# A change to a kernel

A Trainium2 kernel in raw Bass. Each change is traced through the code before it is run; then its result is given, and at the end why.

## The inputs

From the reference program:

~~~python
D_MODEL = 1024
BATCH = 1
SEQ = 4096
DEPTH = 1
DEC_BATCH = 1
DEC_SEQ = 64
PAST_LEN = 4096
CHUNK = 64
RET_HEADS = 4
RET_DK = D_MODEL // 8
RET_DV = D_MODEL // 8
RET_WIDTH = RET_HEADS * RET_DV
ATT_HEAD_DIM = 64
ATT_Q_HEADS = (D_MODEL // 2) // ATT_HEAD_DIM
ATT_KV_HEADS = 2
ATT_GROUP = ATT_Q_HEADS // ATT_KV_HEADS
ATT_WIDTH = ATT_Q_HEADS * ATT_HEAD_DIM
WINDOW = 128
MIX_WIDTH = RET_WIDTH + ATT_WIDTH
IN_WIDTH = (2 * RET_HEADS * RET_DK + RET_HEADS * RET_DV + RET_WIDTH
            + ATT_WIDTH + 2 * ATT_KV_HEADS * ATT_HEAD_DIM + ATT_WIDTH)
ROPE_BASE = 10000.0
NORM_EPS = 1e-6
GN_EPS = 1e-5
kernel_name = "hymba_retention_swa_sink_stream_step"
_drawn_inputs = setup_inputs
def setup_inputs(seed: int = 0) -> dict:
    key = jax.random.key(seed)
    ks = jax.random.split(key, 16)
    f = jnp.float32
    D = D_MODEL
    x_prompt = jax.random.normal(ks[0], (BATCH, SEQ, D), f)
    x_sample = jax.random.normal(ks[1], (DEC_BATCH, DEC_SEQ, D), f)
    c_prompt = jax.random.normal(ks[2], (BATCH, D), f)
    c_sample = jax.random.normal(ks[3], (DEC_BATCH, D), f)
    state_ret = 0.5 * jax.random.normal(ks[4], (DEPTH, DEC_BATCH, RET_HEADS, RET_DK, RET_DV), f)
    cache_k = jax.random.normal(ks[5], (DEPTH, DEC_BATCH, WINDOW, ATT_KV_HEADS, ATT_HEAD_DIM), f)
    cache_v = jax.random.normal(ks[6], (DEPTH, DEC_BATCH, WINDOW, ATT_KV_HEADS, ATT_HEAD_DIM), f)
    norm_g = 1.0 + 0.02 * jax.random.normal(ks[7], (DEPTH, D), f)
    w_ada = 0.5 * jax.random.normal(ks[8], (DEPTH, D, 3 * D), f) * D ** -0.5
    b_ada = 0.01 * jax.random.normal(ks[9], (DEPTH, 3 * D), f)
    w_in = jax.random.normal(ks[10], (DEPTH, D, IN_WIDTH), f) * D ** -0.5
    sink = 0.5 * jax.random.normal(ks[11], (DEPTH, ATT_Q_HEADS), f)
    w_out = jax.random.normal(ks[12], (DEPTH, MIX_WIDTH, D), f) * MIX_WIDTH ** -0.5
    final_g = 1.0 + 0.02 * jax.random.normal(ks[13], (D,), f)
    return {"x_prompt": x_prompt, "x_sample": x_sample, "c_prompt": c_prompt, "c_sample": c_sample,
            "state_ret": state_ret, "cache_k": cache_k, "cache_v": cache_v,
            "norm_g": norm_g, "w_ada": w_ada, "b_ada": b_ada, "w_in": w_in, "sink": sink,
            "w_out": w_out, "final_g": final_g}
def setup_inputs(seed=0):
    import zlib
    import numpy as np
    out = dict(_drawn_inputs(seed))
    spreads = {}
    factors = {'sink': 38.765, 'final_g': 7.524}
    for name, (base, spread) in spreads.items():
        noise = np.random.default_rng([zlib.crc32(name.encode()), seed]).standard_normal(out[name].shape)
        drawn = base * np.exp(spread * noise) if base else spread * noise
        out[name] = __import__('jax').numpy.asarray(drawn.astype(out[name].dtype))
    for name, factor in factors.items():
        out[name] = (out[name] * factor).astype(out[name].dtype)
    return out
~~~

## The kernel

This version passes the check below. Parts that the changes do not touch are left out, as marked.

~~~python
import itertools
from contextlib import ExitStack
import concourse.bass as bass
from concourse import mybir
F32 = mybir.dt.float32
F32R = mybir.dt.float32r
ALU = mybir.AluOpType
ACT = mybir.ActivationFunctionType
P = 128
D = 1024
KC = D // P
SEQ = 4096
NT = SEQ // P
SAMPLE = NT
HALF = P // 2
COLS = 512
# ... lines 17 to 28 left out
def build_program(nc, x_prompt, x_sample, c_prompt, c_sample, state_ret, cache_k, cache_v, norm_g, w_ada,
# ... lines 30 to 34 left out
    with ctx:
# ... lines 36 to 41 left out
        hf = sb("hf", [P, KC, P])
# ... lines 43 to 105 left out
        v_prev = sb("v_prev", [P, P])
        a_gates = [sb(f"a_gate{u}", [P, COLS]) for u in range(2)]
        g_t = sb("g_t", [P, 4, 4, 32])
        yr_in = sb("yr_in", [P, COLS])
        yr_f = sb("yr_f", [P, 4, P])
# ... lines 111 to 113 left out
        out_gate = sb("out_gate", [P, D])
# ... lines 115 to 129 left out
        hf_flat = hf[:, 0:4, :].rearrange("p k r -> p (k r)")
        hhs, hls = [hh0, hh1], [hl0, hl1]
        stages = [stage01[:, 0], stage01[:, 1], stage23[:, 0], stage23[:, 1]]
        bank = [ctx.enter_context(nc.psum_tensor(f"bank{i}", [P, COLS], F32)) for i in range(8)]
# ... lines 134 to 136 left out
        qv_b, kg_b, out0_b, out1_b = bank[0:4]
# ... lines 138 to 159 left out
        fixed_loaded, out_tab_loaded, last_yr_loaded, hb_loaded, yr_loaded, cache_loaded, newer_loaded, older_v_loaded, kv_out = (
            sem(n) for n in ("fixed_loaded", "out_tab_loaded", "last_yr_loaded", "hb_loaded", "yr_loaded", "cache_loaded", "newer_loaded",
                             "older_v_loaded", "kv_out"))
# ... lines 163 to 171 left out
        sb_ready, max_done, bias_done, sarg_done, exp_done, pt_done, pv_ready = (
            sem(n) for n in ("sb_ready", "max_done", "bias_done", "sarg_done", "exp_done", "pt_done", "pv_ready"))
        ag_tanh, ag_done, den_done, rden_done, gate_scaled, gate_turned, ya_done, ya_hi, ya_lo = (
            sem(n) for n in ("ag_tanh", "ag_done", "den_done", "rden_done", "gate_scaled", "gate_turned", "ya_done",
                             "ya_hi", "ya_lo"))
        yr_turned, first_masked = sem("yr_turned"), sem("first_masked")
# ... lines 178 to 180 left out
        yr_hi, yr_split, o0_ready, o1_ready, o0_read, o1_read, x0_added, x1_added = (
            sem(n) for n in ("yr_hi", "yr_split", "o0_ready", "o1_ready", "o0_read", "o1_read", "x0_added", "x1_added"))
# ... lines 183 to 185 left out
        def wait(eng, s, value):
            if not (isinstance(value, int) and value <= 0):
                eng.wait_ge(s, value)
# ... lines 189 to 197 left out
        w_ada_k = w_ada.rearrange("(p k) n -> p k n", k=KC)
        pieces = [("ada", w_ada_k[:, k, 0:2 * D]) for k in range(KC)]
# ... lines 200 to 252 left out
        def split_lo(dve, n):
            dve.wait_ge(w_hi_done, split_no[n] + 1)
            nc.vector.tensor_tensor(part_of(n, True), stage_view(n), part_of(n, False).bitcast(F32),
                                    ALU.subtract).then_inc(w_lo_done, 1)
        FIRST_W, FIRST_GATE = KC, KC + 8
        B_KV, B_Q, B_GATE, B_OUT, B_OUT_LATE = N_EARLY, N_EARLY + 1, N_EARLY + 3, N_EARLY + 5, N_EARLY + 7
        def phase_tiles(eng, slot, last, lead=1):
            for t in range(2 * lead):
                slot(t // 2, t % 2)
            with eng.Fori(lead, NT // 2 - 1) as i:
                slot(i, 0)
                slot(i, 1)
            for t in range(NT - 2, last + 1):
# ... lines 266 to 274 left out
        def y_of(i, t):
            return (hh0, hl0) if static(i) and t == SAMPLE else (yh, yl)
        def key_slots(ak, u):
            return ak[:, 0:3:2, :] if u else ak[:, 1:2, :]
        def window(ak, rows, u, c):
            first = P * u + HALF * c
            return ak[rows, :, :].rearrange("p s r -> p (s r)")[:, first:first + 3 * HALF]
        def pair_of(aq, half):
            return aq[:, 2 * half:2 * half + 2, :].rearrange("p c (t l r) -> p (c t) l r", t=2, l=2)
        def quarter(cols, b):
            return cols[32 * b:32 * (b + 1)]
        def queries_f(half):
            return aqk_f[:, :, 2 * half:2 * half + 2, :]
        def weighed(i, t, c):
            second = kg_b if static(i) and t == SAMPLE else out0_b
            return (second if c else qv_b)[:, 0:KV]
        def ag_bank(i, t):
            return out0_b if static(i) and t == 0 else kg_b
        def static(i):
            return isinstance(i, int)
        def pe_turns(i, t):
            return static(i) and t in (0, SAMPLE)
        @block.sync
        def _(sp):
            for c, src in enumerate((c_prompt, c_sample)):
                sp.dma_start(c_in[:, c, :], src.rearrange("b (p k) -> (b p) k", k=KC)).then_inc(c_loaded, 16)
# ... lines 301 to 305 left out
            for j in range(4):
                sp.dma_start(bias_rows[32 * j:32 * j + 2, :],
                             b_ada[:, j * COLS:(j + 1) * COLS].partition_broadcast(2)).then_inc(mod_loaded, 16)
# ... lines 309 to 319 left out
            sp.dma_start(qdec[:, :], qdec_tab.partition_broadcast(P)).then_inc(tab_loaded, 16)
# ... lines 321 to 323 left out
            def load_blocks(dst, src, loaded):
                for j in range(4):
                    sp.dma_start(dst[32 * j:32 * (j + 1), :].rearrange("r (k i c) -> r k i c", i=4, c=32),
                                 src.rearrange("(i r) (k j c) -> r k i j c", r=32, j=4, c=32)[:, :, :, j, :]
                                 ).then_inc(loaded, 16)
            def slot(i, u):
                t = 2 * i + u
                if static(i) and t == SAMPLE:
# ... lines 332 to 335 left out
                    sp.dma_start(hf[:, :, :].rearrange("p k r -> p (k r)"), h_dram[0]).then_inc(hb_loaded, 16)
# ... lines 337 to 339 left out
                if static(i) and t == 0:
# ... lines 341 to 343 left out
                    sp.dma_start(h_dram[0], hf[:, :, :].rearrange("p k r -> p (k r)")).then_inc(h_stored, 16)
# ... lines 345 to 347 left out
                if not static(i) or 1 <= t < SAMPLE:
                    wait(sp, xn_stored, 16 * t)
                    wait(sp, kt_done, t)
                    load_blocks(xp, xn_dram[t + 1], xp_loaded)
                if not pe_turns(i, t) and (not static(i) or t < SAMPLE):
# ... lines 353 to 355 left out
                    load_blocks(q_row, q_dram[t], q_loaded)
                if static(i) and t + 2 == SAMPLE:
                    sp.wait_ge(b_set, 1)
                    sp.dma_start(xt0[HALF:P, :], x_sample).then_inc(x_loaded, 16)
                if not static(i) or t + 1 <= SAMPLE:
                    wait(sp, h_done, t + 2)
                    sp.dma_start(h_dram[t + 1], hf[:, :, :].rearrange("p k r -> p (k r)")).then_inc(h_stored, 16)
                    wait(sp, zk_read, t + 1)
                    sp.dma_start(rope[:, :], rope_tab[t + 1]).then_inc(rope_loaded, 16)
                if static(i) and t == SAMPLE + 1:
                    sp.wait_ge(b_split, 1)
                    sp.dma_start(hf[:, :, :].rearrange("p k r -> p (k r)"), h_dram[1]).then_inc(hb_loaded, 16)
                if not static(i) or t >= 1:
                    wait(sp, yr_done, t)
                    sp.dma_start(yr_dram[t - 1], r_out[:, :]).then_inc(yr_stored, 16)
                if not pe_turns(i, t) and (not static(i) or t < SAMPLE):
# ... lines 372 to 375 left out
                    load_blocks(k_in, k_dram[t], k_loaded)
                if static(i) and t < 4:
                    load_piece(sp, FIRST_GATE + t)
                if static(i) and t == 0:
                    for j in range(2):
                        sp.dma_start(bias_rows[32 * j:32 * j + 2, :],
                                     b_ada[:, 2 * D + j * COLS:2 * D + (j + 1) * COLS].partition_broadcast(2)
                                     ).then_inc(b_rows_loaded, 16)
                if static(i) and t == 4:
                    sp.wait_ge(gate_rows, 1)
                    for j in range(2):
                        sp.dma_start(gate_dram[:, j * COLS:(j + 1) * COLS], bias_rows[32 * j:32 * j + 2, :]
# ... lines 388 to 390 left out
                if static(i) and t == NT - 2:
                    load_piece(sp, B_Q + 1)
                if static(i) and t == SAMPLE:
                    sp.wait_ge(state_done, NT)
# ... lines 395 to 398 left out
            sp.wait_ge(state_done, NT + 1)
# ... lines 400 to 404 left out
            def aqk_out(i, u):
# ... lines 406 to 411 left out
                if static(i) and t in (NT - 1, SAMPLE):
                    k_new, v_new = (k_prompt, v_prompt) if t == NT - 1 else (k_sample, v_sample)
                    sp.dma_start(k_new.rearrange("p (b c) -> p b c", b=4), key_rows(slice(0, P))).then_inc(kv_out, 16)
                    sp.dma_start(v_new, v_rows[u][:, :]).then_inc(kv_out, 16)
            def aqk_in(i, u):
                t = 2 * i + u
                wait(sp, aqk_stored, 4 * 16 * (t + 1))
                if static(i) and t in (NT - 1, SAMPLE):
                    sp.wait_ge(kv_out, 32 * (t - NT + 2))
# ... lines 421 to 429 left out
            sp.dma_start(sinks, sink.partition_broadcast(P)).then_inc(fixed_loaded, 16)
            aqk_in(0, 0)
            sp.wait_ge(gate_stored, 32)
            sp.dma_start(out_gate[:, :], gate_dram[0:1, :].partition_broadcast(P)).then_inc(out_tab_loaded, 16)
            sp.dma_start(fin_g[:, :], final_g.partition_broadcast(P)).then_inc(out_tab_loaded, 16)
            load_blocks(yr_in, yr_dram[0], yr_loaded)
            def slot_b(i, u):
                t = 2 * i + u
                front = not static(i) or 1 <= t <= SAMPLE
                mid = not static(i) or 1 <= t <= SAMPLE + 1
                prev = (i + (u - 1) // 2, (u + 1) % 2)
                if not static(i) or 1 <= t < SAMPLE:
                    wait(sp, b_split, t + 1)
                    sp.dma_start(hf[:, :, :].rearrange("p k r -> p (k r)"), h_dram[t + 1]).then_inc(hb_loaded, 16)
                if static(i) and t == SAMPLE:
                    sp.wait_ge(qk_turned, t)
                    sp.dma_start(key_rows(slice(0, HALF)), cache_k[HALF:P, :].rearrange("p (b c) -> p b c", b=4)
# ... lines 447 to 452 stand in the diff
                        store_blocks(p_dram[2 * (t - 1) + half], p_in[:, half], p_stored[half])
                    p_back(*prev, 0)
                if front:
                    aqk_out(i, u)
                if mid:
                    p_back(*prev, 1)
                    wait(sp, gate_scaled, t)
# ... lines 460 to 480 stand in the diff
                    wait(sp, y_stored[1 - u], 16 * (i - 1 + u))
                    if static(i) and t - 1 == SAMPLE:
                        sp.wait_ge(b_set, 3)
                        sp.dma_start(xts[1 - u][HALF:P, :], x_sample).then_inc(xb_loaded[1 - u], 16)
                    else:
                        sp.dma_start(xts[1 - u][:, :], x_prompt[bass.ts(t - 1, P), :]).then_inc(xb_loaded[1 - u], 16)
                if static(i) and t == 3:
                    for again in range(2):
                        for b in range(4):
                            sp.dma_start(old_keys[32 * b:32 * (b + 1), 2 * 32 * again:2 * 32 * (again + 1)]
# ... lines 491 to 500 stand in the diff
            sp.wait_ge(y_stored[1], 16 * (NT // 2))
            sp.wait_ge(state_out, 32)
        @block.gpsimd
        def _(pool):
# ... lines 505 to 518 left out
            def slot(i, u):
# ... lines 520 to 528 left out
                if static(i) and t == NT - 2:
                    pool.wait_ge(xn_done, NT)
                    nc.gpsimd.memset(xt0[0:HALF, :], 0.0).then_inc(b_set, 1)
# ... lines 532 to 537 left out
            nc.gpsimd.memset(v_prev[:, :], 0.0).then_inc(b_set, 1)
            def slot_b(i, u):
# ... lines 540 to 548 left out
                if static(i) and t == SAMPLE + 1:
                    pool.wait_ge(y_stored[0], 16 * (NT // 2))
                    nc.gpsimd.memset(xt0[0:HALF, :], 0.0).then_inc(b_set, 1)
                if not static(i) or 1 <= t < SAMPLE:
                    wait(pool, pv_ready, t)
                    nc.gpsimd.tensor_tensor(v_prev[:, :], v_rows[1 - u][:, :], zero.to_broadcast([P, P]),
# ... lines 555 to 557 left out
        def _(act):
# ... lines 559 to 567 left out
            def modulate(i, u, sample=False, chunks=range(KC)):
# ... lines 569 to 575 left out
                c, lo = (1, HALF) if sample else (0, 0)
                if sample:
                    nc.scalar.activation(hf[:, :, 0:HALF], heads(xn[:, :], KC)[:, :, 0:HALF], ACT.Copy)
                for k in chunks:
# ... lines 580 to 584 left out
                    last = nc.scalar.activation(hf[:, k, lo:P], src, ACT.Identity, bias=h_shift[:, k, c:c + 1],
                                                scale=h_scale[:, k, c:c + 1])
                last.then_inc(h_done, 1)
            def split_hb(i, u):
# ... lines 589 to 596 left out
                nc.scalar.activation(h_of(i, t)[0][:, :, :], hf[:, :, :], ACT.Copy).then_inc(bh_hi, 1)
            def slot(i, u):
                t = 2 * i + u
                front = not static(i) or t <= SAMPLE
                back = not static(i) or t >= 1
# ... lines 602 to 609 left out
                if static(i) and t == NT - 2:
# ... lines 611 to 633 left out
            modulate(0, 0, chunks=range(KC // 2, KC))
# ... lines 635 to 641 left out
            def softmax(i, u, half):
                t = 2 * i + u
                n = 2 * t + half + 1
                wait(act, bias_done, n)
                wait(act, pt_done, n - 2)
                p_out = p_in[:, half].rearrange("p b (g k c) -> p b g k c", g=2, k=3)
                for g in range(2):
                    scores_g = s_banks[2 * half + g]
                    for c in range(2):
                        m = 4 * half + 2 * g + c
                        whole, part = 2 * c * P, P + c * HALF
                        nc.scalar.activation(p_out[:, :, g, 2 * c, :],
                                             scores_g[:, whole:whole + P].rearrange("p (b c) -> p b c", b=4), ACT.Exp,
                                             bias=s_bias[:, m:m + 1], scale=SCORE_SCALE, accum_out=sums[:, m, 0:1])
                        nc.scalar.activation(p_out[:, 2 * c:2 * c + 2, g, 1, :],
                                             scores_g[:, part:part + HALF].rearrange("p (b c) -> p b c", b=2), ACT.Exp,
                                             bias=s_bias[:, m:m + 1], scale=SCORE_SCALE, accum_out=sums[:, m, 1:2])
                wait(act, sarg_done, n)
                nc.scalar.activation(sums[:, 4 * half:4 * half + 4, 2], sink_arg[:, 4 * half:4 * half + 4],
                                     ACT.Exp).then_inc(exp_done, 1)
            def slot_b(i, u):
                t = 2 * i + u
                front = not static(i) or t <= SAMPLE
                mid = not static(i) or 1 <= t <= SAMPLE + 1
                back = not static(i) or 2 <= t <= SAMPLE + 2
                prev = (i + (u - 1) // 2, (u + 1) % 2)
                def kv_rows_out():
# ... lines 669 to 671 left out
                    rows = slice(HALF if static(i) and t == SAMPLE else 0, P)
                    nc.scalar.activation(key_rows(rows), kg_b[rows, 0:P].rearrange("p (b c) -> p b c", b=4), ACT.Copy)
                    nc.scalar.activation(v_rows[u][rows, :], kg_b[rows, P:2 * P], ACT.Copy).then_inc(kv_done, 1)
                def aq_rows_out():
                    wait(act, zb_ready, 3 * t + 2)
                    for g in range(2):
# ... lines 678 to 684 stand in the diff
                    nc.scalar.activation(squares[:, 0:COLS], xr[:, 0:COLS], ACT.Square, scale=D ** -0.5, accum_out=ssq[:, 0:1]).then_inc(fsq0_done, 1)
# ... lines 686 to 691 stand in the diff
                        act.wait_ge(zb_ready, 3 * 2)
                    wait(act, o1_ready, t - 2)
                    nc.scalar.activation(y_of(i, t - 2)[0][:, 4:8, :].rearrange("p j (i r) -> p j i r", i=4),
# ... lines 695 to 705 stand in the diff
                    if static(i) and t == 0:
                        split_hb(0, 1)
                    wait(act, zb_ready, 3 * t + 3)
                    wait(act, gate_turned, t - 1)
                    for g in range(2):
# ... lines 711 to 731 left out
        def _(dve):
# ... lines 733 to 749 left out
            def split_h(i, u):
# ... lines 751 to 753 left out
                V.tensor_copy(hhs[u][:, :, :], hf[:, :, :]).then_inc(hi_done, 1)
                wait(dve, hi_done, t + 1)
                V.tensor_tensor(hls[u][:, :, :], hf[:, :, :], hhs[u][:, :, :].bitcast(F32), ALU.subtract).then_inc(lo_done, 1)
            def split_hb(i, u):
                t = 2 * i + u
                wait(dve, bh_hi, t + 1)
                V.tensor_tensor(h_of(i, t)[1][:, :, :], hf[:, :, :], h_of(i, t)[0][:, :, :].bitcast(F32),
                                ALU.subtract).then_inc(b_split, 1)
# ... lines 762 to 771 left out
            def slot(i, u):
                t = 2 * i + u
                front = not static(i) or t <= SAMPLE
                back = not static(i) or t >= 1
# ... lines 776 to 783 left out
                if back:
# ... lines 785 to 801 left out
                if back:
# ... lines 803 to 820 left out
                if back:
                    wait(dve, gn_rstd_done, t)
                    wait(dve, yr_stored, 16 * (t - 1))
                    for h in range(RH):
                        cols = slice(h * DK, (h + 1) * DK)
                        last = V.tensor_scalar(r_out[:, cols], out_b[:, cols], gn_mv[:, h, 0:1], gn_rstd[:, h:h + 1],
                                               ALU.subtract, ALU.mult)
# ... lines 828 to 850 left out
                if static(i) and t == NT - 2:
# ... lines 852 to 854 left out
                if static(i) and t == 0:
                    dve.wait_ge(state_loaded, 16)
                    for h in range(RH):
                        V.tensor_scalar(state_s[:, h * DK:(h + 1) * DK], state_s[:, h * DK:(h + 1) * DK],
                                        GAMMA[h] ** -HALF, None, ALU.mult)
# ... lines 860 to 871 left out
                if static(i) and t == 4:
                    dve.wait_ge(ada_used, KC + 4)
# ... lines 874 to 879 left out
            dve.wait_ge(ada_used, KC)
# ... lines 881 to 883 left out
            turned = upd_b[:, :].rearrange("p (b r) -> p b r", b=4)
            for j in range(2):
                V.tensor_copy(h_shift[:, 4 * j:4 * j + 4, :], turned[:, :, 32 * j:32 * j + 2]).then_inc(mod_rows_out, 1)
            for j in range(2):
                norm_col = turned[:, :, 64 + 32 * j + 2:64 + 32 * j + 3]
                V.tensor_copy(g_col[:, 4 * j:4 * j + 4].unsqueeze(2), norm_col).then_inc(mod_rows_out, 1)
            dve.wait_ge(mod_rows_out, 5)
            for j in range(2):
                last = V.scalar_tensor_tensor(h_scale[:, 4 * j:4 * j + 4, :], turned[:, :, 64 + 32 * j:64 + 32 * j + 2], 1.0,
# ... lines 893 to 897 left out
            for k in range(KC // 2):
                last = V.tensor_scalar(hf[:, k, :], xb0[:, k * P:(k + 1) * P], h_scale[:, k, 0:1],
                                       h_shift[:, k, 0:1], ALU.mult, ALU.add)
            last.then_inc(h_front, 1)
            front = slice(0, KC // 2)
            dve.wait_ge(h_front, 1)
            V.tensor_copy(hh0[:, front, :], hf[:, front, :]).then_inc(hi_front, 1)
            dve.wait_ge(hi_front, 1)
            V.tensor_tensor(hl0[:, front, :], hf[:, front, :], hh0[:, front, :].bitcast(F32), ALU.subtract).then_inc(lo_front, 1)
            back = slice(KC // 2, KC)
            dve.wait_ge(h_done, 1)
            V.tensor_copy(hh0[:, back, :], hf[:, back, :]).then_inc(hi_done, 1)
            dve.wait_ge(hi_done, 1)
            V.tensor_tensor(hl0[:, back, :], hf[:, back, :], hh0[:, back, :].bitcast(F32), ALU.subtract).then_inc(lo_done, 1)
# ... lines 912 to 918 left out
            def row_max(i, u, half):
                t = 2 * i + u
                n = 2 * t + half + 1
                wait(dve, sb_ready, n)
                wait(dve, sarg_done, n - 1)
                for g in range(2):
                    if static(i) and t == 0:
                        for outside in (slice(0, P), slice(3 * HALF, 4 * HALF)):
                            V.tensor_scalar(s_banks[2 * half + g][:, outside], s_banks[2 * half + g][:, outside], 0.0, MASKED,
                                            ALU.mult, ALU.add).then_inc(first_masked, 1)
                        dve.wait_ge(first_masked, 4 * half + 2 * g + 2)
                    m = 4 * half + 2 * g
                    last = V.tensor_reduce(s_max[:, m:m + 2], s_banks[2 * half + g][:, 0:6 * HALF].rearrange("p (c k) -> p c k", c=2),
                                           mybir.AxisListType.X, ALU.max)
                last.then_inc(max_done, 1)
                hs = slice(4 * half, 4 * half + 4)
                wait(dve, max_done, n)
                wait(dve, exp_done, n - 2)
                V.scalar_tensor_tensor(s_bias[:, hs], s_max[:, hs], -SCORE_SCALE, neg_sink[:, hs], ALU.mult,
                                       ALU.min).then_inc(bias_done, 1)
                wait(dve, bias_done, n)
                V.tensor_tensor(sink_arg[:, hs], s_bias[:, hs], neg_sink[:, hs], ALU.subtract).then_inc(sarg_done, 1)
            def turn_p(i, u, half):
                t = 2 * i + u
                wait(dve, p_loaded[half], 16 * (t + 1))
                wait(dve, pv_ready, t)
                V.transpose(s_row[:, half].rearrange("p b n -> p (b n)"),
                            p_in[:, half].rearrange("p b n -> p (b n)")).then_inc(pt_done, 1)
            def split_yr(i, u):
                t = 2 * i + u
                last_one = static(i) and t == SAMPLE
                if last_one:
                    dve.wait_ge(last_yr_loaded, 4 * 16)
# ... lines 952 to 969 stand in the diff
                mid = not static(i) or 1 <= t <= SAMPLE + 1
                back = not static(i) or 2 <= t <= SAMPLE + 2
                prev = (i + (u - 1) // 2, (u + 1) % 2)
                nxt = (i + (u + 1) // 2, (u + 1) % 2)
# ... lines 974 to 982 left out
                if back:
                    wait(dve, pv_ready, t - 1)
                    wait(dve, gate_turned, t - 1)
                    for c in range(2):
# ... lines 987 to 993 stand in the diff
                    wait(dve, ya_hi, t - 1)
                    wait(dve, o1_ready, t - 2)
                    y_hi, y_lo = y_of(i, t - 2)
# ... lines 997 to 1009 stand in the diff
                    V.tensor_reduce(den, sums, mybir.AxisListType.X, ALU.add).then_inc(den_done, 1)
                    wait(dve, den_done, t)
                    for c, b, l in itertools.product(range(2), repeat=3):
                        last = V.reciprocal(quarter(rden, 2 * c + b).rearrange("p (h l g) -> p h l g", h=2, l=2)[:, :, l, :],
# ... lines 1014 to 1016 left out
                    wait(dve, ag_done, t)
# ... lines 1018 to 1024 left out
                if front:
# ... lines 1026 to 1030 left out
                    last.then_inc(ag_done, 1)
                if mid:
                    turn_p(*prev, 0)
                if not static(i) or 2 <= t + 1 <= SAMPLE:
                    split_hb(*nxt)
                if mid:
                    turn_p(*prev, 1)
# ... lines 1038 to 1040 left out
                if static(i) and t == NT - 1:
                    dve.wait_ge(cache_loaded, 8 * 16)
                    V.transpose(old_keys_t, old_keys).then_inc(old_turned, 1)
                if front:
# ... lines 1045 to 1050 left out
                    for half in range(2):
                        V.tensor_tensor(pair_of(aq_l, half), queries_f(half), pair_of(aq_h, half).bitcast(F32), ALU.subtract)
                    if static(i) and t == SAMPLE:
                        dve.wait_ge(old_turned, 1)
                        V.tensor_tensor(ak_l[:, 0, :], old_keys_t, ak_h[:, 0, :].bitcast(F32), ALU.subtract)
                    V.tensor_tensor(key_slots(ak_l, u).rearrange("p s (i r) -> p s i r", i=4),
                                    aqk_f[:, :, 4, :].unsqueeze(1).to_broadcast([P, 1 + u, 4, 32]),
                                    key_slots(ak_h, u).rearrange("p s (i r) -> p s i r", i=4).bitcast(F32),
                                    ALU.subtract).then_inc(qk_lo, 1)
                def turn_gate():
                    wait(dve, g_loaded, 16 * t)
                    wait(dve, ya_lo, t - 1)
                    wait(dve, ya_hi, t - 1)
                    V.transpose(g_t[:, :, :, :].rearrange("p i j r -> p (i j r)"), a_gates[1 - u][:, :]).then_inc(gate_turned, 1)
                if mid and not back:
                    turn_gate()
                if back:
                    if static(i) and t in (2, SAMPLE + 2):
                        dve.wait_ge(out_tab_loaded, 32 if t == 2 else 48)
                    xr = xts[u]
                    wait(dve, o0_ready, t - 1)
                    wait(dve, x1_added, t - 2)
                    wait(dve, yr_split, t - 1)
                    V.tensor_tensor(o_part, out0_b[:, :], out_gate[:, 0:COLS], ALU.mult).then_inc(o0_read, 1)
# ... lines 1075 to 1087 stand in the diff
            mm = nc.tensor.matmul
            def dense(out, xh, xl, weights, part=(0, 1, 2), chunks=range(KC), first=True, last=True):
                w_hi, w_lo = weights
                passes = [(xh, w_hi), (xh, w_lo), (xl, w_hi)]
                for n in part:
                    a, b = passes[n]
                    for k in chunks:
                        ins = mm(out, a[:, k, :], b[:, k, :], start=first and n == part[0] and k == chunks[0],
                                 stop=last and n == part[-1] and k == chunks[-1])
                return ins
            def group(g):
                return wh[:, g], wl[:, g]
            def transpose_x(t):
                pe.wait_ge(xn_done, t + 1)
                for k in range(KC):
# ... lines 1103 to 1107 left out
            for k in range(KC):
# ... lines 1109 to 1111 left out
                for j in range(4):
                    last = mm(out_b[32 * j:32 * j + 32, :], c_wide[:, k, :], stages[slot_of[k]][:, j * COLS:(j + 1) * COLS],
                              start=k == 0, stop=k == KC - 1, tile_position=(0, 32 * j))
# ... lines 1115 to 1119 left out
            def dense_first(out, g):
                if g == 0:
                    pe.wait_ge(w_hi_done, 1)
                    pe.wait_ge(hi_front, 1)
                    dense(out, hh0, hl0, group(0), part=(0,), chunks=range(4), last=False)
                    pe.wait_ge(lo_front, 1)
                    dense(out, hh0, hl0, group(0), part=(2,), chunks=range(4), first=False, last=False)
                    pe.wait_ge(w_hi_done, 2)
                    pe.wait_ge(hi_done, 1)
                    dense(out, hh0, hl0, group(0), part=(0,), chunks=range(4, 8), first=False, last=False)
                    pe.wait_ge(lo_done, 1)
                    dense(out, hh0, hl0, group(0), part=(2,), chunks=range(4, 8), first=False, last=False)
                    pe.wait_ge(w_lo_done, 2)
                    return dense(out, hh0, hl0, group(0), part=(1,), first=False)
                pe.wait_ge(w_hi_done, 2 * g + 2)
                dense(out, hh0, hl0, group(g), part=(0,), last=False)
                pe.wait_ge(lo_done, 1)
                dense(out, hh0, hl0, group(g), part=(2,), first=False, last=False)
                pe.wait_ge(w_lo_done, 2 * g + 2)
                return dense(out, hh0, hl0, group(g), part=(1,), first=False)
            def dense_kv(i, u):
# ... lines 1141 to 1145 left out
                else:
                    wait(pe, ag_done, t)
                dense(kg_b[:, 0:KV], *h_of(i, t), (wkvh, wkvl)).then_inc(zb_ready, 1)
            def slot(i, u):
                t = 2 * i + u
                front = not static(i) or t <= SAMPLE
                back = not static(i) or t >= 1
                first = static(i) and t == 0
                h_hi, h_lo = hhs[u], hls[u]
                if front:
                    if first:
                        dense_first(za0[:, :], 0).then_inc(za_ready, 1)
                    else:
                        wait(pe, lo_done, t + 1)
                        wait(pe, v_done, t)
                        dense(za0[:, :], h_hi, h_lo, group(0)).then_inc(za_ready, 1)
                if back:
# ... lines 1163 to 1183 left out
                if static(i) and t == SAMPLE + 1:
# ... lines 1185 to 1187 left out
                    dense(qv_b[:, :], hh0, hl0, group(0)).then_inc(zb_ready, 1)
                    pe.wait_ge(w_lo_done, split_no[B_OUT - 1] + 1)
                    dense(ag_bank(0, 0)[:, :], hh0, hl0, group(1)).then_inc(zb_ready, 1)
                if first:
                    transpose_x(1)
                if front:
                    wait(pe, rg_done, t)
                    if first:
                        dense_first(za1[:, :], 1).then_inc(za_ready, 1)
                    else:
                        dense(za1[:, :], h_hi, h_lo, group(1)).then_inc(za_ready, 1)
# ... lines 1199 to 1206 left out
                    if first:
                        dense_first(za0[:, :], 2).then_inc(za_ready, 1)
                    else:
                        dense(za0[:, :], h_hi, h_lo, group(2)).then_inc(za_ready, 1)
                if front:
                    wait(pe, zk_read, t + 1)
                    early, late = ((0, 2), (1,)) if first else ((0, 1), (2,))
                    if first:
                        pe.wait_ge(w_hi_done, 8)
                    dense(za1[:, :], h_hi, h_lo, group(3), part=early, last=False)
# ... lines 1217 to 1222 left out
                    if first:
                        pe.wait_ge(w_lo_done, 8)
                    dense(za1[:, :], h_hi, h_lo, group(3), part=late, first=False).then_inc(za_ready, 1)
# ... lines 1226 to 1236 left out
            def scores(i, u):
                t = 2 * i + u
                if static(i) and t == 0:
                    pe.wait_ge(b_set, 2)
                wait(pe, qk_hi, t + 1)
                wait(pe, qk_lo, t + 1)
                for half in range(2):
                    wait(pe, exp_done, 2 * (t - 1) + half + 1)
                    for c in range(2):
                        for n, (q, k) in enumerate(((aq_h, ak_h), (aq_h, ak_l), (aq_l, ak_h))):
                            for g in range(2):
                                rows = slice(g * HD, (g + 1) * HD)
                                last = mm(s_banks[2 * half + g][:, c * 3 * HALF:(c + 1) * 3 * HALF],
                                          q[rows, 2 * half + c, :],
                                          window(k, rows, u, c), start=n == 0, stop=n == 2, tile_position=(g * HD, 0))
                    last.then_inc(sb_ready, 1)
            def weigh(i, u):
                t = 2 * i + u
                if static(i) and t == SAMPLE:
                    pe.wait_ge(older_v_loaded, 32)
                    pe.wait_ge(newer_loaded, 32)
                else:
                    wait(pe, v_shifted, t)
                wait(pe, kv_done, t + 1)
                wait(pe, ag_done, t + 1)
                wait(pe, o0_read, t)
                wait(pe, pt_done, 2 * t + 2)
                p_t = s_row[:, :, :, :].rearrange("p h i (g k r) -> p (h i) g k r", g=2, k=3)
                for c in range(2):
                    v = v_rows[u] if c else v_prev
                    for g in range(2):
                        cols = slice(g * HD, (g + 1) * HD)
                        mm(weighed(i, t, c)[cols, :], v[:, cols], p_t[:, :, g, 2 * c, :], start=True, stop=False,
                           tile_position=(0, g * HD))
                for g in range(2):
                    cols = slice(g * HD, (g + 1) * HD)
                    for c in range(2):
                        rows = slice(c * HALF, (c + 1) * HALF)
                        v = v_prev if c else v_rows[u]
                        last = mm(weighed(i, t, c)[cols, :], v[rows, cols], p_t[rows, :, g, 1, :], start=False, stop=True,
                                  tile_position=(c * HALF, g * HD))
                last.then_inc(pv_ready, 1)
            def slot_b(i, u):
                t = 2 * i + u
                front = not static(i) or 1 <= t <= SAMPLE
                mid = not static(i) or 1 <= t <= SAMPLE + 1
# ... lines 1283 to 1289 stand in the diff
                    if static(i) and t == 2:
                        weigh(0, 0)
                    if early:
                        scores(*prev)
                    wait(pe, ya_done, t - 1)
                    wait(pe, aq_done, t)
                    dense(qv_b[:, :], *h_of(i, t), group(0)).then_inc(zb_ready, 1)
                    wait(pe, kv_done, t + 1)
                    dense(kg_b[:, :], *h_of(i, t), group(1)).then_inc(zb_ready, 1)
                if back:
# ... lines 1300 to 1322 stand in the diff
                        wait(pe, ya_done, t - 1)
                    weigh(*prev)
            phase_tiles(pe, slot_b, SAMPLE + 2, lead=2)
def tables():
    import numpy as np
    f = np.float32
    inv = f(1) / np.power(10000.0, (np.arange(0, DK, 2, dtype=f) / f(DK)).astype(np.float64)).astype(f)
    row = np.arange((NT + 1) * P).astype(f)
    row[SAMPLE * P + HALF:] = SEQ + np.arange(HALF)
    ang = (row[:, None] * inv[None, :]).astype(np.float64)
    cos, sin = np.cos(ang), np.sin(ang)
    rope = np.concatenate([cos, -sin, sin], axis=1).astype(f).reshape(NT + 1, P, 192)
# ... lines 1335 to 1341 left out
_OUTS = [("y_prompt", (SEQ, D), (1, SEQ, D)), ("y_sample", (HALF, D), (1, HALF, D)),
# ... lines 1343 to 1345 left out
_SHAPES = {"x_prompt": (SEQ, D), "x_sample": (HALF, D), "c_prompt": (1, D), "c_sample": (1, D),
           "state_ret": (RH, DK, DK), "cache_k": (P, P), "cache_v": (P, P), "norm_g": (1, D), "w_ada": (D, 3 * D),
           "b_ada": (1, 3 * D), "w_in": (D, IN_W), "sink": (1, QH), "w_out": (D, D), "final_g": (1, D)}
def kernel(**inputs):
# ... lines 1350 to 1361 left out
    args.append(nc.dram_tensor("xn_scratch", (NT + 1, P, D), F32, kind="Internal").ap())
    args.append(nc.dram_tensor("q_scratch", (NT + 1, P, COLS), F32, kind="Internal").ap())
    args.append(nc.dram_tensor("k_scratch", (NT + 1, P, COLS), F32, kind="Internal").ap())
    args.append(nc.dram_tensor("aqk_scratch", (NT + 1, P, 4 * 160), F32, kind="Internal").ap())
    args.append(nc.dram_tensor("p_scratch", (2 * (NT + 1), P, 4 * 3 * HALF), F32, kind="Internal").ap())
    args.append(nc.dram_tensor("g_scratch", (NT + 1, P, COLS), F32, kind="Internal").ap())
    args.append(nc.dram_tensor("h_scratch", (NT + 1, P, D), F32, kind="Internal").ap())
    args.append(nc.dram_tensor("yr_scratch", (NT + 1, P, COLS), F32, kind="Internal").ap())
# ... lines 1370 to 1373 left out
~~~

## The check

Each version is built for the chip and then run in the instruction-level simulator with its race detector on. The run must end, and the outputs must be finite and agree with the reference within bounds. A version can fail by a data race, a semaphore race, a deadlock, NaN or inf, wrong values, a read of memory that it has not written, or a refusal by the build. The simulator fills memory that was never written with NaN and refuses most reads of bytes that still belong to an earlier tile.

## Change 1, to the kernel above

~~~diff
--- before.py
+++ after.py
@@ -447,6 +447,10 @@
                                  ).then_inc(newer_loaded, 16)
                     sp.wait_ge(v_shifted, t - 1)
                     sp.dma_start(v_rows[u][0:HALF, :], cache_v[HALF:P, :]).then_inc(newer_loaded, 16)
+                if static(i) and t == SAMPLE + 1:
+                    sp.wait_ge(pv_ready, t - 1)
+                    for again in range(2):
+                        sp.dma_start(v_prev[HALF * again:HALF * (again + 1), :], cache_v[0:HALF, :]).then_inc(older_v_loaded, 16)
                 if mid:
                     for half in range(2):
                         wait(sp, exp_done, 2 * (t - 1) + half + 1)
@@ -460,21 +464,21 @@
                     store_blocks(g_dram[t - 1], a_gates[1 - u][:, :].rearrange("p (b n) -> p b n", b=4), g_stored)
                 if front:
                     aqk_in(i, u)
+                if static(i) and t == SAMPLE + 2:
+                    sp.wait_ge(o1_read, NT)
+                    sp.dma_start(out_gate[:, :], gate_dram[1:2, :].partition_broadcast(P)).then_inc(out_tab_loaded, 16)
                 if not static(i) or t >= 3:
                     wait(sp, fin_done, t - 2)
                     if static(i) and t - 3 == SAMPLE:
                         sp.dma_start(y_sample, xts[1 - u][HALF:P, :]).then_inc(y_stored[1 - u], 16)
                     else:
                         sp.dma_start(y_prompt[bass.ts(t - 3, P), :], xts[1 - u][:, :]).then_inc(y_stored[1 - u], 16)
-                if static(i) and t == SAMPLE + 2:
-                    sp.wait_ge(o1_read, NT)
-                    sp.dma_start(out_gate[:, :], gate_dram[1:2, :].partition_broadcast(P)).then_inc(out_tab_loaded, 16)
+                if not static(i) or 2 <= t <= SAMPLE:
+                    wait(sp, yr_turned, t - 1)
+                    load_blocks(yr_in, yr_dram[t - 1], yr_loaded)
                 if static(i) and t == SAMPLE:
                     sp.wait_ge(b_split, SAMPLE + 1)
                     load_blocks(hf_flat, yr_dram[t], last_yr_loaded)
-                if not static(i) or 2 <= t <= SAMPLE:
-                    wait(sp, yr_turned, t - 1)
-                    load_blocks(yr_in, yr_dram[t - 1], yr_loaded)
                 if mid:
                     wait(sp, g_stored, 4 * 16 * t)
                     sp.dma_start(a_gates[1 - u][:, :], g_dram[t - 1]).then_inc(g_loaded, 16)
@@ -491,10 +495,6 @@
                                          .rearrange("r (i c) -> r i c", i=2),
                                          cache_k[0:HALF, :].rearrange("(i r) (b c) -> r i b c", r=32, b=4)[:, :, b, :]
                                          ).then_inc(cache_loaded, 16)
-                if static(i) and t == SAMPLE + 1:
-                    sp.wait_ge(pv_ready, t - 1)
-                    for again in range(2):
-                        sp.dma_start(v_prev[HALF * again:HALF * (again + 1), :], cache_v[0:HALF, :]).then_inc(older_v_loaded, 16)
             phase_tiles(sp, slot_b, SAMPLE + 3, lead=2)
             sp.wait_ge(kv_out, 64)
             sp.wait_ge(y_stored[0], 16 * (NT // 2 + 1))
@@ -678,7 +678,8 @@
                         last = nc.scalar.activation(aqk_row[:, 2 * g:2 * g + 2, 0:P].rearrange("p e (j c) -> p e j c", j=4),
                                                     by_blocks(qv_b[:, g * KV:(g + 1) * KV]), ACT.Copy)
                     last.then_inc(aq_done, 1)
-                if not static(i) or t >= 3:
+                ending = static(i) and t == SAMPLE + 1
+                def squares_of_row():
                     xr = xts[1 - u]
                     wait(act, x0_added, t - 2)
                     wait(act, fsum_done, t - 3)
@@ -686,6 +687,11 @@
                     wait(act, x1_added, t - 2)
                     wait(act, fsq0_done, t - 2)
                     nc.scalar.activation(squares[:, COLS:D], xr[:, COLS:D], ACT.Square, scale=D ** -0.5, accum_out=ssq[:, 1:2]).then_inc(fsq_done, 1)
+                if ending:
+                    softmax(*prev, 0)
+                    softmax(*prev, 1)
+                elif not static(i) or t >= 3:
+                    squares_of_row()
                 if back:
                     wait(act, ya_done, t - 1)
                     if static(i) and t == 2:
@@ -695,11 +701,13 @@
                                          g_t[:, :, :, :].rearrange("p i j r -> p j i r"), ACT.Copy).then_inc(ya_hi, 1)
                 if static(i) and t == 1:
                     kv_rows_out()
-                if mid:
+                if ending:
+                    squares_of_row()
+                elif mid:
                     softmax(*prev, 0)
                 if front and not (static(i) and t == 1):
                     kv_rows_out()
-                if mid:
+                if mid and not ending:
                     softmax(*prev, 1)
                 if front:
                     aq_rows_out()
@@ -952,18 +960,22 @@
                     dve.wait_ge(yr_split, t)
                 else:
                     wait(dve, yr_loaded, 4 * 16 * (t + 1))
-                wait(dve, x1_added, t - 2 if last_one else t - 1)
-                V.transpose(yr_f[:, :, :].rearrange("p k r -> p (k r)"),
+                wait(dve, x1_added, t - 1)
+                turned = hf[:, 4:8, :] if static(i) and t == NT - 1 else yr_f
+                V.transpose(turned[:, :, :].rearrange("p k r -> p (k r)"),
                             hf_flat if last_one else yr_in[:, :]).then_inc(yr_turned, 1)
+                if static(i) and t == NT - 1:
+                    row_max(i + 1, 0, 0)
+                    row_max(i + 1, 0, 1)
                 wait(dve, yr_turned, t + 1)
                 y_hi, y_lo = y_of(i, t)
                 if static(i) and t in (0, SAMPLE):
                     dve.wait_ge(zb_ready, 3 * 2 if t == 0 else 3 * (SAMPLE + 1))
                 else:
                     wait(dve, o1_ready, t)
-                V.tensor_copy(y_hi[:, 0:4, :], yr_f[:, :, :]).then_inc(yr_hi, 1)
+                V.tensor_copy(y_hi[:, 0:4, :], turned[:, :, :]).then_inc(yr_hi, 1)
                 wait(dve, yr_hi, t + 1)
-                V.tensor_tensor(y_lo[:, 0:4, :], yr_f[:, :, :], y_hi[:, 0:4, :].bitcast(F32), ALU.subtract).then_inc(yr_split, 1)
+                V.tensor_tensor(y_lo[:, 0:4, :], turned[:, :, :], y_hi[:, 0:4, :].bitcast(F32), ALU.subtract).then_inc(yr_split, 1)
             def slot_b(i, u):
                 t = 2 * i + u
                 front = not static(i) or t <= SAMPLE
@@ -987,7 +999,7 @@
                         ya_c = g_t[:, 2 * c:2 * c + 2, :, :].rearrange("p t (h l) r -> p h t (l r)", h=2)
                         last = V.tensor_tensor(ya_c, weighed(i, t - 2, c).rearrange("p (h t n) -> p h t n", h=2, t=2), ya_c, ALU.mult)
                     last.then_inc(ya_done, 1)
-                if mid:
+                if mid and not (static(i) and t == SAMPLE + 1):
                     row_max(*prev, 0)
                     row_max(*prev, 1)
                 if back:
@@ -997,13 +1009,13 @@
                     V.tensor_tensor(y_lo[:, 4:8, :].rearrange("p j (i r) -> p j i r", i=4), ya,
                                     y_hi[:, 4:8, :].rearrange("p j (i r) -> p j i r", i=4).bitcast(F32),
                                     ALU.subtract).then_inc(ya_lo, 1)
+                if static(i) and t == SAMPLE + 1:
+                    split_yr(i + (u - 1) // 2, (u + 1) % 2)
                 if not static(i) or t >= 3:
                     wait(dve, frstd_done, t - 2)
                     V.scalar_tensor_tensor(xts[1 - u][:, :], xts[1 - u][:, :], rstd, fin_g[:, :], ALU.mult, ALU.mult).then_inc(fin_done, 1)
-                if back and not (static(i) and t - 2 == SAMPLE):
+                if back and not (static(i) and t - 2 >= NT - 1):
                     split_yr(i - 1, u)
-                if static(i) and t == SAMPLE + 1:
-                    split_yr(i + (u - 1) // 2, (u + 1) % 2)
                 if mid:
                     wait(dve, exp_done, 2 * t)
                     wait(dve, gate_scaled, t - 1)
@@ -1075,13 +1087,17 @@
                     wait(dve, xb_loaded[u], 16 * i)
                     wait(dve, o0_read, t - 1)
                     V.tensor_tensor(xr[:, 0:COLS], xr[:, 0:COLS], o_part, ALU.add).then_inc(x0_added, 1)
-                    if mid:
+                    if static(i) and t == SAMPLE:
+                        split_yr(i + (u - 1) // 2, (u + 1) % 2)
+                    if mid and not (static(i) and t == SAMPLE + 1):
                         turn_gate()
                     wait(dve, o1_ready, t - 1)
                     wait(dve, x0_added, t - 1)
                     V.tensor_tensor(o_part, out1_b[:, :], out_gate[:, COLS:D], ALU.mult).then_inc(o1_read, 1)
                     wait(dve, o1_read, t - 1)
                     V.tensor_tensor(xr[:, COLS:D], xr[:, COLS:D], o_part, ALU.add).then_inc(x1_added, 1)
+                    if static(i) and t == SAMPLE + 1:
+                        turn_gate()
             phase_tiles(dve, slot_b, SAMPLE + 3, lead=2)
         @block.tensor
         def _(pe):
@@ -1283,7 +1299,7 @@
                 back = not static(i) or 2 <= t <= SAMPLE + 2
                 prev = (i + (u - 1) // 2, (u + 1) % 2)
                 early = static(i) and t in (1, 2)
-                if mid and not early:
+                if mid and not early and not (static(i) and t == SAMPLE + 1):
                     scores(*prev)
                 if front:
                     dense_kv(i, u)
@@ -1300,23 +1316,29 @@
                     if static(i) and t == 2:
                         pe.wait_ge(w_lo_done, len(split_pieces))
                         pe.wait_ge(ag_done, 1)
-                    y_hi, y_lo = y_of(i, t - 2)
-                    last_tile = static(i) and t - 2 == SAMPLE
+                    y = y_of(i, t - 2)
                     wait(pe, yr_split, t - 1)
-                    wait(pe, ya_hi, t - 1)
-                    wait(pe, ya_lo, t - 1)
-                    wait(pe, o0_read, t - 2)
-                    dense(out0_b[:, :], y_hi, y_lo, group(2), chunks=range(4, 8) if last_tile else range(KC),
-                          first=not last_tile).then_inc(o0_ready, 1)
-                    wait(pe, o1_read, t - 2)
-                    dense(out1_b[:, :], y_hi, y_lo, group(3), chunks=range(4, 8) if last_tile else range(KC),
-                          first=not last_tile).then_inc(o1_ready, 1)
-                if static(i) and t == SAMPLE + 1:
-                    pe.wait_ge(yr_split, SAMPLE + 1)
-                    pe.wait_ge(o0_read, t - 1)
-                    dense(out0_b[:, :], *y_of(i, SAMPLE), group(2), chunks=range(4), last=False)
-                    pe.wait_ge(o1_read, t - 1)
-                    dense(out1_b[:, :], *y_of(i, SAMPLE), group(3), chunks=range(4), last=False)
+                    if not (static(i) and t > SAMPLE):
+                        wait(pe, ya_hi, t - 1)
+                        wait(pe, ya_lo, t - 1)
+                        wait(pe, o0_read, t - 2)
+                        dense(out0_b[:, :], *y, group(2)).then_inc(o0_ready, 1)
+                        wait(pe, o1_read, t - 2)
+                        if static(i) and t == SAMPLE:
+                            dense(out1_b[:, :], *y, group(3), part=(0, 1), last=False)
+                            scores(i, u)
+                            dense(out1_b[:, :], *y, group(3), part=(2,), first=False).then_inc(o1_ready, 1)
+                        else:
+                            dense(out1_b[:, :], *y, group(3)).then_inc(o1_ready, 1)
+                    else:
+                        wait(pe, o0_read, t - 2)
+                        dense(out0_b[:, :], *y, group(2), chunks=range(4), last=False)
+                        wait(pe, o1_read, t - 2)
+                        dense(out1_b[:, :], *y, group(3), chunks=range(4), last=False)
+                        wait(pe, ya_hi, t - 1)
+                        wait(pe, ya_lo, t - 1)
+                        dense(out0_b[:, :], *y, group(2), chunks=range(4, 8), first=False).then_inc(o0_ready, 1)
+                        dense(out1_b[:, :], *y, group(3), chunks=range(4, 8), first=False).then_inc(o1_ready, 1)
                 if mid and not (static(i) and t == 1):
                     wait(pe, aq_done, t + 1 if front else t)
                     if not front:
~~~

### Trace

1. The hunks, in order.
 - SP, t=33: the `v_prev` loads (`older_v_loaded`) move from the slot's end to before the p stores.
 - SP: the `out_gate` load at t=34 moves before the y store, and the `yr_in` load moves before the `hf_flat` load.
 - ACT: at t=33 (`ending`) both softmaxes of tile 32 run before the squares.
 - DVE `split_yr`: the wait is `x1_added >= t-1` for every tile. Tile 31 turns into `hf[:, 4:8, :]` instead of `yr_f`, and it runs `row_max` of tile 32.
 - DVE `slot_b`: `row_max` is dropped at t=33. `split_yr(32)` runs before the `fin_done` step. `split_yr(31)` moves from slot 33 to slot 32, after `x0_added`. `turn_gate` at t=33 moves to the end of the slot.
 - PE: scores of tile 32 move from slot 33 into slot 32, between passes of the `out1_b` product. For t>32 the products into `out0_b` and `out1_b` are split into chunks 0-3 and 4-7, with the `ya_hi`/`ya_lo` waits between them.

2. The trips. `phase_tiles` with lead 2 runs t=0..3 static, i=2..14 in the loop (t=4..29), then t=30 onward static. PE ends at 34; SP and DVE end at 35. The altered static branches fall on t=31..34. In a middle trip such as t=10, PE still takes the branch with `ya_hi`, `ya_lo` and `o0_read` waited before `dense(out0_b...)`.

3. `v_prev` at t=33. `sp.wait_ge(pv_ready, t - 1)` is 32. `pv_ready` reaches 32 at weigh(31), which is the last reader of the old `v_prev`. That weigh is issued in PE slot 32. It needs `pt_done` 64, `ag_done` 32 and `o0_read` 31, and none of these comes from SP slot 33. Pool's copy stops at t<32. weigh(32) waits `older_v_loaded` 32. This closes.

4. `out_gate` at t=34. `o1_read` 32 is the DVE read for tile 31 in slot 33, after that slot's `out_gate[:, 0:COLS]` read. The next reader waits `out_tab_loaded` 48. The load no longer waits behind `fin_done` 32, which it did not need. This closes.

5. `yr_in` and `hf_flat` at t=32. `yr_turned` 31 comes from `split_yr(30)`, run in DVE slot 32 before its front. `yr_loaded` then reaches 64*32, which `split_yr(31)` waits for. `hf_flat` waits `b_split` 33. It writes chunks 0-3 only, so it does not overlap `hf[:, 4:8, :]`.

6. Is `hf[:, 4:8, :]` free for the transpose of tile 31? Its last load is h_dram[32], issued in SP slot 31. Its readers are the ACT copy (`bh_hi` 33) and the DVE subtraction in `split_hb(32)`. DVE waits `bh_hi` 33 for the first in slot 31. The second precedes the `x1_added` 30 operation of slot 31 on the same queue, and `split_yr(31)` waits for 30. The Trainium skill describes VectorE as a strict FIFO. The shape is 4x128 = 512 columns, as in `yr_f`. Any alias made by unprinted buffer lines cannot be judged.

7. Does scores(32) inside PE slot 32 deadlock?
 - It waits `qk_hi` 33, `qk_lo` 33 and `exp_done` 63 and 64.
 - `qk_lo` 33 is issued in DVE's front, before DVE waits `o0_ready` 31. The products it depends on (qv and kg of tile 32) precede the y product on PE.
 - `exp_done` 64 is softmax(31, 1) in ACT slot 32, needing `bias_done` 64 from `row_max(31)`. `row_max(31)` reads scores(31), issued at the head of PE slot 32.
 - `split_yr(31)` then waits `sb_ready` 65 and 66, both issued before `o1_ready` 31. It waits `o1_ready` 31 only afterwards.
 
 There is no cycle in the printed lines.

8. Does scores break the open `out1_b` group? `part=(0, 1), last=False` starts the group and `part=(2,), first=False` ends it. Scores write `s_banks`, named separately from the four output banks. The placement of `s_banks` is left out, but the old code used them beside the output banks. The accumulation flags are consistent.

9. ACT and DVE at t=33. softmax(32) needs `bias_done` 65 and 66 from slot 32, and `pt_done` 63 and 64 from `turn_p(31)`. The `sums` it overwrites were reduced for tile 31 (`den_done` 32) before `row_max(32)` on DVE. The order holds.

10. PE slot 33, tile 31. `static(i) and t > SAMPLE` is true, so the else branch runs. Its waits before the first write are `wait(pe, yr_split, t - 1)`, value 32, and `wait(pe, o0_read, t - 2)`, value 31. Then it runs `dense(out0_b[:, :], *y, group(2), chunks=range(4), last=False)`. Who else holds `out0_b` at that moment?
 - weigh(31), the last work of PE slot 32, writes `weighed(i, 31, c)`. The helper is `second = kg_b if static(i) and t == SAMPLE else out0_b`; 31 is not SAMPLE, so c=1 lies in `out0_b[:, 0:KV]`.
 - Its reader is DVE slot 33: `V.tensor_tensor(ya_c, weighed(i, t - 2, c)...)` with t-2=31, incrementing `ya_done` to 32.

 So the dense product must come after `ya_done` 32. The old code had that through `ya_hi` and `ya_lo` >= 32 before the product.

11. Could another wait supply it?
 - `yr_split` 32 now comes from `split_yr(31)` in DVE slot 32, before the `ya` multiply of slot 33.
 - `o0_read` 31 is also slot 32, for tile 30.
 - `wait(pe, ya_done, t - 1)` ahead of the qv product stands under `front`, false at t=33.
 - The other `ya_done` wait stands under `if not front`, after the dense products.
 - `scores(*prev)` at the head is excluded at t=33.
 - `ya_hi` and `ya_lo` 32 are waited only after chunks 0-3 of both banks.

 Nothing orders PE's write after DVE's read.

12. The consequence. DVE's read waits `pv_ready` 32 and `gate_turned` 32, and must also pass the rest of slot 32: `turn_gate`, then the `o1_read` and `x1_added` operations. PE can proceed straight from weigh(31) into `out0_b` with start set, overwriting the c=1 weighted values. The Trainium skill's PSUM page says any matmul write overlapping a VectorE access of one bank and quadrant is a collision that hardware does not arbitrate. Even without exact overlap in time, the write and the read are unordered.

13. t=34, tile 32. The same early product is harmless there: `weighed(16, 32, 1)` is `kg_b`, and `o0_read` 32 guards `out0_b`. The `out1_b` products are guarded by `o1_read` 31 and 32. The fault is confined to t=33.

14. Weighing. The slot 32 reordering holds, with no cycle found. The missing order between weigh(31)'s reader and the early `out0_b` product is present on every schedule. Lost values for the last prompt tile would follow from it, but the unordered PSUM access is met first. The forecast is a data race on `out0_b`.

Verdict before the run: it fails with a data race (chance of passing: 4 in 100).

### Result

The version failed with a data race.

~~~text
PsumBankConflict: PSUM bank conflict (core 0): DVE READ(bank2) and the earlier PE WRITE(bank2) both use PSUM bank 2, partitions 0-31, and nothing orders them: the earlier instruction is PE instruction #8702 and engine DVE is only synchronized with PE instructions through #8692.
Prior Instruction I-7000 :  PE Matmult out=[dt.float32@bank2_set:[[512, 128], [1, 512]]] in=[dt.float32r@wh_set+8704:[[16384, 128], [1, 512]], dt.float32r@yl_set+128:[[1024, 128], [1, 128]]] start_tensor_calc=False stop_tensor_calc=False tile_size=(128, 128) tile_position=(0, 0) 
Current Instruction I-3912 : DVE TensorTensor out=[dt.float32@g_t_set+256:[[512, 128], [64, 2], [128, 2], [1, 64]]] in=[dt.float32@bank2_set:[[512, 128], [1, 256]], dt.float32@g_t_set+256:[[512, 128], [64, 2], [128, 2], [1, 64]]] op=AluOpType.mult  update:S[ya_done]++1
~~~

## Trying a fix

Steps 10 and 11 found it. Bank2 is `out0_b`; DVE's g_t multiply raising `ya_done` is the reader. PE #8702 is the tenth matmul (`yl` pass, chunk 1) of slot 33's early product; #8692 ends weigh(31). PE needs `ya_done` 32 before that product.

~~~diff
--- before.py
+++ after.py
@@ -1333,4 +1333,5 @@
                     else:
                         wait(pe, o0_read, t - 2)
+                        pe.wait_ge(ya_done, NT)
                         dense(out0_b[:, :], *y, group(2), chunks=range(4), last=False)
                         wait(pe, o1_read, t - 2)
~~~

`ya_done` reaches 32 when DVE has read tile 31's weighted values, so the first `out0_b` matmul of slot 33 now follows that read. The multiply needs `pv_ready` 32 and `gate_turned` 32, both reachable without PE slot 33, so no cycle opens. At slot 34 the count is already met, and `kg_b` holds tile 32's half. The main remaining risk is a second fault among the moved loads, or an alias in unprinted lines. Chance of passing: 86 in 100.

The patched version passed the check.

The run confirms that the one wait clears the reported race and that no second fault stops the check; the patched version was not run on a chip. It cures the fault: PE's write now follows DVE's read. It gives up the overlap of that product with tile 31's multiply. It also holds back chunks 0-3 of `out1_b`, which could go first, guarded by `o1_read` 31. At slot 34 it adds no order.

## Why change 1 failed

A wait taken for its data may also guard the bank that the product writes. The old wait for `ya_hi` and `ya_lo` 32 stood before the whole product. It supplied operands, and through `ya_done` it also kept the product behind the last reader of the previous tenant.

A chip could be harmed: the start matmul can overwrite values not yet read, and the Trainium skill's PSUM page says hardware raises an error on simultaneous access without arbitrating.

The trace in hindsight. Step 10 decided it by pairing weigh(31)'s half with the early dense product, and step 11 held in finding no substitute for the moved waits. Steps 6 and 8 rested partly on left-out buffer and `s_banks` lines. The patched version keeps the `hf` reuse, the scores placed between `out1_b` passes and the reordered loads, so in the simulator those doubts close. Step 13 agrees with the patch: at t=34 PE has already waited for that count before weigh(32).

To carry over. When a write moves ahead of a wait, as when part of a product runs early, check whether that wait also guarded the output bank: for each earlier tenant of the PSUM bank, find what still orders the write after its readers.
